# A change to a kernel

A Trainium2 kernel in raw Bass. Each change is traced through the code before it is run; then its result is given, and at the end why.

## The inputs

From the reference program:

~~~python
D_MODEL = 2048
BATCH = 1
SEQ = 256
DEPTH = 1
DEC_BATCH = 8
DEC_SEQ = 1
PAST_LEN = 2048
PAGE_SIZE = 128
D_MIX = D_MODEL
D_HGRN = D_MIX // 2
HGRN_DK = 128
HGRN_DV = 128
HGRN_HEADS = D_HGRN // HGRN_DV
D_FORGET = HGRN_HEADS * HGRN_DK
D_POOL = D_MIX - D_HGRN
POOL_WINDOWS = (2, 4, 8, 16)
N_POOL = len(POOL_WINDOWS)
D_PG = D_POOL // N_POOL
POOL_BUF = max(POOL_WINDOWS) - 1
D_IN = 2 * D_FORGET + 2 * D_HGRN + D_POOL
D_FF = -(-(8 * D_MODEL) // (3 * 256)) * 256
PLE_DIM = 256
CHUNK = 16
EPS = 1e-6
kernel_name = "hymba_hgrn2_multiscale_pool_decoder"
_drawn_inputs = setup_inputs
def setup_inputs(seed: int = 0) -> dict:
    key = jax.random.key(seed)
    ks = jax.random.split(key, 20)
    f32 = jnp.float32
    def nrm(k, shape, scale):
        return jax.random.normal(k, shape, f32) * scale
    def gain(k, shape):
        return 1.0 + 0.02 * jax.random.normal(k, shape, f32)
    return {
        'x_prompt': nrm(ks[0], (BATCH, SEQ, D_MODEL), 1.0),
        'x_sample': nrm(ks[1], (DEC_BATCH, DEC_SEQ, D_MODEL), 1.0),
        'state_hgrn': nrm(ks[2], (DEPTH, DEC_BATCH, HGRN_HEADS, HGRN_DK, HGRN_DV), 0.5),
        'state_pool': nrm(ks[3], (DEPTH, DEC_BATCH, POOL_BUF, D_POOL), 1.0),
        'p_prompt': nrm(ks[4], (DEPTH, BATCH, SEQ, PLE_DIM), 1.0),
        'p_sample': nrm(ks[5], (DEPTH, DEC_BATCH, DEC_SEQ, PLE_DIM), 1.0),
        'g_mix': gain(ks[6], (DEPTH, D_MODEL)),
        'w_in': nrm(ks[7], (DEPTH, D_MODEL, D_IN), D_MODEL ** -0.5),
        'lb_logits': nrm(ks[8], (DEPTH, D_FORGET), 0.5),
        'g_head': gain(ks[9], (DEPTH, HGRN_DV)),
        'w_pool': nrm(ks[10], (DEPTH, N_POOL, D_PG, D_PG), D_PG ** -0.5),
        'pool_scale': gain(ks[11], (DEPTH, D_POOL)),
        'w_out': nrm(ks[12], (DEPTH, D_MIX, D_MODEL), D_MIX ** -0.5),
        'g_ffn': gain(ks[13], (DEPTH, D_MODEL)),
        'w_gate_up': nrm(ks[14], (DEPTH, D_MODEL, 2 * D_FF), D_MODEL ** -0.5),
        'w_down': nrm(ks[15], (DEPTH, D_FF, D_MODEL), D_FF ** -0.5),
        'w_ple': nrm(ks[16], (DEPTH, PLE_DIM, D_MODEL), PLE_DIM ** -0.5),
        'g_ple': gain(ks[17], (DEPTH, D_MODEL)),
        'w_ple_gate': nrm(ks[18], (DEPTH, D_MODEL, D_MODEL), D_MODEL ** -0.5),
        'g_final': gain(ks[19], (D_MODEL,)),
    }
def setup_inputs(seed=0):
    import zlib
    import numpy as np
    out = dict(_drawn_inputs(seed))
    spreads = {}
    factors = {'g_head': 7.106, 'pool_scale': 5.444, 'g_ffn': 4.746, 'g_ple': 7.438, 'g_final': 2.91}
    for name, (base, spread) in spreads.items():
        noise = np.random.default_rng([zlib.crc32(name.encode()), seed]).standard_normal(out[name].shape)
        drawn = base * np.exp(spread * noise) if base else spread * noise
        out[name] = __import__('jax').numpy.asarray(drawn.astype(out[name].dtype))
    for name, factor in factors.items():
        out[name] = (out[name] * factor).astype(out[name].dtype)
    return out
~~~

## The kernel

This version passes the check below. Parts that the changes do not touch are left out, as marked.

~~~python
from contextlib import ExitStack
import numpy as np
import concourse.bass as bass
from concourse import mybir
ALU = mybir.AluOpType
ACT = mybir.ActivationFunctionType
F32 = mybir.dt.float32
F16 = mybir.dt.float16
U8 = mybir.dt.uint8
P = 128
D = 2048
KT = D // P
SEQ = 256
NSAMP = 8
TOK = SEQ + NSAMP
# ... lines 16 to 28 left out
TPG = COLS // P
RAW_SLOTS = 4
HL_SLOTS = 8
# ... lines 32 to 49 left out
                 narrow=False, by_block=False, tpg=TPG):
        self.dmas, self.narrow = dmas, narrow
        self.groups, self.bpg, self.closed, self.after_pad = groups, bpg, closed, after_pad
        self.vstep = vstep or bpg
        self.tpg = tpg
        self.b0 = prev.b_end if prev else 0
        self.v0 = prev.v_end if prev else 0
        self.t0 = prev.t_end if prev else 0
        self.a0 = prev.a_end if prev else 0
        self.l0 = list(prev.l_end) if prev else [0] * RAW_SLOTS
        self.b_end = self.b0 + groups * bpg
        self.v_end = self.v0 + groups * self.vstep
        closings = groups * (bpg if closed else 1)
        self.t_end = self.t0 + tpg * closings
        self.a_end = self.a0 + (0 if by_block else (TPG - 1) * (closings - narrow))
        self.per = [sum((self.v0 + j) % RAW_SLOTS == s for j in range(bpg)) for s in range(RAW_SLOTS)]
        self.l_end = [self.l0[s] + groups * self.per[s] * dmas for s in range(RAW_SLOTS)]
    def block(self, i, j):
        return i * self.bpg + (self.b0 + j)
    def raw_slot(self, j):
        return (self.v0 + j) % RAW_SLOTS
    def hl_slot(self, j, half=0):
        return (self.v0 + half * self.vstep + j) % HL_SLOTS
    def landed(self, i, j):
        s = self.raw_slot(j)
        own = sum(self.raw_slot(k) == s for k in range(j + 1))
        return i * (self.per[s] * self.dmas) + (self.l0[s] + own * self.dmas)
    def pad(self, i):
        return self.after_pad if isinstance(i, int) and i == 0 else self.vstep - self.bpg
    def raw_before(self, i, j):
        return RAW_SLOTS - (self.pad(i) if j < RAW_SLOTS - self.pad(i) else 0)
    def hl_before(self, i, j):
        return HL_SLOTS - (self.pad(i) if j < HL_SLOTS - self.pad(i) else 0)
    def tile(self, i, n, j=0):
        return (j * self.tpg if self.closed else i * self.tpg) + (self.t0 + n)
    def one_tile(self, i):
        return self.narrow and isinstance(i, int) and i == self.groups - 1
    def tile_done(self, i, n, j=0):
        if self.one_tile(i):
            return "used", self.block(i, 2 * n + 1) + 1
        if n == TPG - 1:
            return "used", self.block(i, j if self.closed else self.bpg - 1) + 1
        return "acc_done", (j if self.closed else i) * (TPG - 1) + (self.a0 + n + 1)
S_IN = Stage(None, 10, 8)
OUT_GROUPS = D // COLS
S_OUT_O, S_OUT_P = [], []
for _ in range(OUT_GROUPS - 1):
    S_OUT_O.append(Stage(S_OUT_O[-1] if S_OUT_O else S_IN, 1, 4))
S_POOL = Stage(S_OUT_O[-1], 1, 2, closed=True)
S_OUT_O.append(Stage(S_POOL, 1, 4))
for _ in range(OUT_GROUPS):
    S_OUT_P.append(Stage(S_OUT_P[-1] if S_OUT_P else S_OUT_O[-1], 1, 4))
S_PLE = Stage(S_OUT_P[-1], 1, 4, closed=True)
S_FFN0 = Stage(S_PLE, 1, 8, dmas=2)
S_FFN = Stage(S_FFN0, DFF // 256 - 1, 8, by_block=True)
S_DOWN = Stage(S_FFN, D // 256, FT // 4, vstep=FT // 4 + 1, by_block=True, tpg=2)
S_GATE = Stage(S_DOWN, 4, 8, after_pad=1, narrow=True)
NBLOCKS = S_GATE.b_end
SIG_FFN = 6 * TPG
SIG_GATE = SIG_FFN + 2 * (DFF // 256)
IN_COLS = (0, 2, 4, 1, 3, 5, 6, 7, 8, 9)
IN_KIND = ("q", "f", "v", "q", "f", "v", "g", "g", "u", "u")
IN_HALF = (0, 0, 0, 1, 1, 1, 0, 1, 0, 1)
IN_GATED = (0, 1, 3, 4, 6, 7)
IN_BLOCKS = S_IN.b_end
QUAD_AT = (17, 41)
SAMPLE_AT = (26, 38, 50, 58)
BUF_AT, U_LAST_AT, OSS_AT = 44, (73, 81), 71
RMS_AT, ROOT_AT, SAMPLE_ROOT_AT = 64, 65, 72
O_NORM_AT, O_MIX_AT, SAMPLE_MIX_AT = (66, 67, 69, 71), (68, 70, 72, 74), 75
WINDOW_AT = (75, 77, 82, 84)
PD_HI_AT, PD_LO_AT = 86, 88
X_TURN_AT, X_LOAD_AT, PT_AT, CONST_AT = 42, 16, 16, 8
X_FIRST = 27
VEC_K, EXP_K = 8, 10
FFN_SPLITS = (6, 9, 12)
HALF_T = TOK // 2
FAST_PAIRS = (0, 1)
NPAIRS = len(FAST_PAIRS)
DOWN_PAIRS = (2, 4, 6, 8)
# ... lines 130 to 136 stand in the diff
MIX_BLOCKS = [(S_IN, b // 8, b % 8) for b in range(IN_BLOCKS)]
MIX_BLOCKS += [(st, 0, j) for st in S_OUT_O[:-1] for j in range(4)]
POOL_AT = len(MIX_BLOCKS)
MIX_BLOCKS += [(S_POOL, 0, j) for j in range(2)]
MIX_BLOCKS += [(st, 0, j) for st in S_OUT_O[-1:] + S_OUT_P for j in range(4)]
MIX_END = len(MIX_BLOCKS)
MIX_BLOCKS += [(S_PLE, 0, j) for j in range(4)]
JOBS = [("xs", "dve"), ("xq", "dve"), ("vec", "dve")]
JOBS += [(f"n1_{k}", "dve") for k in range(KT)]
for _b in range(MIX_END):
    if _b == PT_AT:
        JOBS += [(f"pt_{k}", "dve") for k in range(2)]
    for _c in range(QUADS):
        _r = _b - QUAD_AT[_c]
        if _r == 0:
            JOBS += [(f"dg_{_c}_{a}", "dve") for a in range(2)]
        elif _r in range(2, 16, 2):
            JOBS += [(f"lv_{_c}_{_r // 2 - 1}", "dve")]
        elif _r in (9, 11):
            JOBS += [(f"vt_{2 * _c + (_r - 9) // 2}", "act")]
        elif _r == 16:
            JOBS += [(f"cr_{_c}", "act")]
        elif _r in (18, 19):
            JOBS += [(f"ks_{2 * _c + _r - 18}", "act")]
        elif _r in (20, 21):
            JOBS += [(f"o_{2 * _c + _r - 20}", "act")]
        elif _r == 22:
            JOBS += [(f"sf_{_c}", "act")]
    for _p in range(PAIRS):
        _r = _b - SAMPLE_AT[_p]
        if _r == 0:
            JOBS += [(f"kv_{_p}", "act")]
        elif _r in (2, 4):
            JOBS += [(f"ou_{_p}_{_r - 2 + j}", "dve") for j in range(2)]
        elif _r == 10:
            JOBS += [(f"os_{_p}", "dve")]
    if _b == BUF_AT:
        JOBS += [("sb", "dve")]
    if _b in U_LAST_AT:
        JOBS += [(f"ut_{U_LAST_AT.index(_b)}", "act")]
    if _b == OSS_AT:
        JOBS += [("oss", "dve")]
    if _b in O_MIX_AT:
        JOBS += [(f"ot_{O_MIX_AT.index(_b)}", "dve")]
JOBS += [("hs", "dve"), ("hb", "dve"), ("es", "dve")]
Y_GROUPS = (range(0, 4), range(4, 8), range(8, 12))
Y_AT = (1, 3, 5)
for _c in range(3):
    JOBS += [(f"yp_{_c}_0", "dve"), (f"yp_{_c}_1", "act")]
JOBS += [("ya", "dve"), ("yp_3_1", "act"), ("yq", "act"), ("yb", "dve"), ("yp_3_0", "act")]
Y_LATE, Y_CUT, Y_EARLY = 12 * P, 6 * P, 8 * P
LATE_TILES = (2, 3)
LATE_COLS, LAST_COLS = slice(P, TOK), slice(0, P)
SUMS_BEHIND, LAST_TURNS_BEHIND = 30, 8
JOB = {name: n for n, (name, _) in enumerate(JOBS)}
JOB_BANKS = 4
MASKS = P + 2 * (P - 2)
def job_value(name):
    return JOB[name] + 1
def drained_value(n):
    return sum(e == JOBS[n][1] for _, e in JOBS[:n + 1])
def drain_of(name):
    return JOBS[JOB[name]][1], drained_value(JOB[name])
def build(nc, io):
    with ExitStack() as ctx:
        def sb(name, shape, dt=F32):
            return ctx.enter_context(nc.sbuf_tensor(name, shape, dt))
        def sem(name):
            return ctx.enter_context(nc.semaphore(name))
        raw = sb("raw", [P, RAW_SLOTS, BLOCK_KT * COLS])
        hl = sb("hl", [P, 2, HL_SLOTS * BLOCK_KT * COLS], F16)
        hi, lo = (hl[:, n, :].rearrange("p (s c) -> p s c", s=HL_SLOTS) for n in range(2))
        nrm = sb("nrm", [P, KT * TOK])
        mix = sb("mix", [P, KT * TOK])
        xe = sb("xe", [P, 3 * D])
        big = sb("big", [P, 6 * HEADS * TOK])
        hid = sb("hid", [P, KT * TOK])
        n_hi = nrm[:, 0:KT * TOK // 2].bitcast(F16).rearrange("p (k t) -> p k t", t=TOK)
        n_lo = nrm[:, KT * TOK // 2:].bitcast(F16).rearrange("p (k t) -> p k t", t=TOK)
        m_hi = mix[:, 0:KT * TOK // 2].bitcast(F16).rearrange("p (k t) -> p k t", t=TOK)
# ... lines 217 to 308 left out
        idle16 = hi[:, HL_SLOTS - 1, 0:TOK]
        acc = ctx.enter_context(nc.psum_tensor("acc", [P, TPG, 512], F32))
        wrk = ctx.enter_context(nc.psum_tensor("wrk", [P, JOB_BANKS, 512], F32))
        es_bank = JOB["es"] % JOB_BANKS
        third = [wrk[:, (es_bank + n) % JOB_BANKS, :] for n in (1, 2)]
        class Sums:
            def __init__(self, half, last=False):
                self.pair = acc[:, 2 * half:2 * half + 2, 0:TOK]
                self.a, self.b, self.c = acc[:, 2 * half, :], acc[:, 2 * half + 1, :], third[half]
# ... lines 318 to 328 left out
        job_done = sem("job_done")
# ... lines 330 to 339 left out
        n_hi_ready, n_ready, n_odd = sem("n_hi_ready"), sem("n_ready"), sem("n_odd")
# ... lines 341 to 360 left out
        def y_bank(eng, name):
            eng.wait_ge(job_done, job_value(name))
            return wrk[:, JOB[name] % JOB_BANKS, :]
# ... lines 364 to 503 left out
        def _(act):
# ... lines 505 to 511 left out
            def gates(st, i, ns, c, j=0, reuse=False):
                for n in ns:
# ... lines 514 to 516 left out
                    if st is S_IN and IN_KIND[i] == "f":
                        head, tail, smp = pieces(gate_t[:, n, :])
                        nc.scalar.activation(head, acc[:, n, 0:P], ACT.Sigmoid, scale=c)
                        nc.scalar.activation(backwards(tail), acc[:, n, P:SEQ], ACT.Sigmoid, scale=c)
                        nc.scalar.activation(smp, acc[:, n, SEQ:TOK], ACT.Sigmoid, scale=c).then_inc(gate_ready, 1)
                        continue
                    nc.scalar.activation(gate_t[:, n, :], acc[:, n, 0:TOK], ACT.Sigmoid, scale=c).then_inc(gate_ready, 1)
# ... lines 524 to 561 left out
            for k in range(KT):
# ... lines 563 to 571 left out
                nc.scalar.activation(n_hi[:, k, 0:SEQ], wrk[:, JOB[f"n1_{k}"] % JOB_BANKS, 0:SEQ], ACT.Copy,
                                     scale=gm8[:, k:k + 1]).then_inc(n_hi_ready, 1)
            def evict_in(i):
# ... lines 575 to 580 left out
                for n in range(TPG):
                    wait_tile(act, S_IN, i, n)
                    if IN_KIND[i] == "v":
                        head, tail, smp = pieces(v_all[:, TPG * IN_HALF[i] + n, :])
                        nc.scalar.activation(head, acc[:, n, 0:P], ACT.Copy, scale=C_N)
                        nc.scalar.activation(backwards(tail), acc[:, n, P:SEQ], ACT.Copy, scale=C_N)
                        nc.scalar.activation(smp, acc[:, n, SEQ:TOK], ACT.Copy, scale=C_N).then_inc(acc_free, 1)
                        continue
                    nc.scalar.activation(dst[:, TPG * IN_HALF[i] + n, :], acc[:, n, 0:TOK], ACT.Copy, scale=C_N)\
# ... lines 590 to 604 left out
            def quad_part(c, r):
                if r in range(0, 14, 2):
                    pack_keys(c, r // 2)
                if r in (9, 11):
                    name = f"vt_{2 * c + (r - 9) // 2}"
                    wait_job(name)
                    nc.scalar.activation(v_tok[:, r - 9:r - 7], wrk[:, JOB[name] % JOB_BANKS, :]
                                         .rearrange("p (h a v) -> p h a v", h=2, a=2), ACT.Copy).then_inc(drained["act"], 1)
                elif r == 16:
                    wait_job(f"cr_{c}")
                    nc.scalar.activation(scores[:, 2], wrk[:, JOB[f"cr_{c}"] % JOB_BANKS, :]
                                         .rearrange("p (h t) -> p h t", h=4), ACT.Copy).then_inc(drained["act"], 1)
                elif r in (18, 19):
                    name = f"ks_{2 * c + r - 18}"
                    wait_job(name)
                    nc.scalar.activation(k_end_tok[:, 2 * r - 36:2 * r - 34], wrk[:, JOB[name] % JOB_BANKS, :]
                                         .rearrange("p (h a v) -> p h a v", h=2, a=2), ACT.Copy).then_inc(drained["act"], 1)
                elif r in (20, 21):
# ... lines 623 to 626 left out
                    o_ps = wrk[:, JOB[f"o_{p}"] % JOB_BANKS, :].rearrange("p (h a v) -> p h a v", h=2, a=2)
# ... lines 628 to 632 left out
                elif r == 22:
# ... lines 634 to 636 left out
                    nc.scalar.activation(s_final[:], wrk[:, JOB[f"sf_{c}"] % JOB_BANKS, :]
# ... lines 638 to 641 left out
            def sample_part(p, r):
                if r == 0:
# ... lines 644 to 646 left out
                    nc.scalar.activation(kv_smp, wrk[:, JOB[f"kv_{p}"] % JOB_BANKS, :].bitcast(F16)
# ... lines 648 to 659 left out
            def pooled(j):
                for n in range(TPG):
                    wait_tile(act, S_POOL, 0, n, j)
                    k = TPG * j + n
                    nc.scalar.activation(m_hi[:, 8 + k, :], acc[:, n, 0:TOK], ACT.Copy, scale=ps8[:, k:k + 1])\
# ... lines 665 to 670 left out
            for b in range(MIX_END):
# ... lines 672 to 684 left out
                if b in U_LAST_AT:
                    n = U_LAST_AT.index(b)
                    wait_job(f"ut_{n}")
                    nc.scalar.activation(u_last[:, n * 512:(n + 1) * 512],
                                         wrk[0:POOL_BUF + NSAMP, JOB[f"ut_{n}"] % JOB_BANKS, :], ACT.Copy)\
# ... lines 690 to 705 left out
            for j in range(4):
                if j < 3:
                    split(S_FFN0, 0, j)
                for n in range(TPG):
                    wait_tile(act, S_PLE, 0, n, j)
                    nc.scalar.activation(e_all[:, TPG * j + n, :], acc[:, n, 0:TOK], ACT.Copy, scale=C_N)\
# ... lines 712 to 729 left out
            def ffn_group(i, nxt, i_nxt):
# ... lines 731 to 735 left out
                for n in range(2):
                    nc.scalar.activation(gate_t[:, n, :], acc[:, n, 0:TOK], ACT.Sigmoid, scale=C_FFN).then_inc(gate_ready, 1)
# ... lines 738 to 781 left out
            def late_sigmoid(n, cols, value):
                act.wait_ge(tail_acc, value)
                src = acc[:, late_bank(n, cols), cols]
# ... lines 785 to 812 left out
        def _(dve):
# ... lines 814 to 857 left out
            def bank(name):
                return wrk[:, JOB[name] % JOB_BANKS, :]
            nc.vector.memset(idle16, 0.0).then_inc(idle_ready, 1)
# ... lines 861 to 945 left out
            def evict_in(i):
# ... lines 947 to 949 left out
                for n in range(TPG):
# ... lines 951 to 956 left out
                    elif IN_KIND[i] == "q":
                        head, tail, smp = pieces(q_all[:, k, :])
                        for dst, src, gate in zip((head, backwards(tail), smp), pieces(acc[:, n, :]), pieces(gate_t[:, n, :])):
                            last = stt(dst, src, C_N * QSCALE, gate, ALU.mult, ALU.mult)
                        last.then_inc(acc_free, 1)
                    else:
                        stt(sg_all[:, k, :], acc[:, n, 0:TOK], C_N, gate_t[:, n, :], ALU.mult, ALU.mult).then_inc(acc_free, 1)
# ... lines 964 to 1108 left out
            def pooled(j):
                for n in range(TPG):
                    k = TPG * j + n
                    dve.wait_ge(mix_hi, PAIRS + k + 1)
                    stt(m_lo[:, 8 + k, :], acc[:, n, 0:TOK], ps8[:, k:k + 1], m_hi[:, 8 + k, :],
                        ALU.mult, ALU.subtract).then_inc(acc_free, 1)
            def out_tiles(st, i):
                for n in range(TPG):
                    wait_tile(dve, st, 0, n)
                    h = h_all[:, i * TPG + n, :]
                    stt(h, acc[:, n, 0:TOK], C_N, h, ALU.mult, ALU.add).then_inc(acc_free, 1)
# ... lines 1120 to 1228 left out
            def gate_ffn(g):
                dve.wait_ge(gate_ready, g * 2 + (SIG_FFN + 2))
                stt(tg32[:], acc[:, 0:2, 0:TOK], C_FFN, gate_t[:, 0:2, :], ALU.mult, ALU.mult).then_inc(acc_free, 2)
            def evac_ffn0():
                gate_ffn(0)
                dve.wait_ge(acc_free, S_FFN0.tile(0, 2))
                for n in range(2):
                    wait_tile(dve, S_FFN0, 0, 2 + n)
                    last = stt(a32[:, n, :], acc[:, 2 + n, 0:TOK], C_FFN, tg32[:, n, :], ALU.mult, ALU.mult)
# ... lines 1238 to 1536 left out
            dve.wait_ge(tail_chain, 6)
            late_gain(3, slice(P, SEQ))
            tt(h_smp.rearrange("p (b k) -> p b k", k=KT), h_all[:, :, SEQ:TOK].rearrange("p k b -> p b k"),
               g_fin.unsqueeze(1).to_broadcast([P, NSAMP, KT]), ALU.mult).then_inc(hg_part, 1)
            late_rstd("ya", 7, 2, slice(1, 3), 1)
            dve.wait_ge(drained["act"], drain_of("yp_2_1")[1])
            scaled(1, slice(0, Y_EARLY))
            scaled(1, slice(Y_EARLY, Y_LATE))
            late_tile(2, LAST_COLS, 3, 8, True)
            late_gain(2, LAST_COLS)
            late_tile(3, LAST_COLS, 4, 12, False)
            late_gain(3, LAST_COLS)
            late_rstd("yb", 8, 1, slice(0, 1), 2)
            dve.wait_ge(drained["dve"], drain_of("yp_2_0")[1])
            scaled(0, slice(0, Y_CUT))
            scaled(0, slice(Y_CUT, Y_LATE))
        @block.tensor
        def _(pe):
            mm = nc.tensor.matmul
            def first_block(small):
                for kk in range(BLOCK_KT):
                    pe.wait_ge(drained["dve"], drain_of(f"n1_{kk}")[1])
                    for n in range(TPG):
                        out, cols = acc[:, n, 0:TOK], slice(kk * COLS + n * P, kk * COLS + (n + 1) * P)
                        mm(out, hi[:, 0, cols], n_hi[:, kk, :], start=kk == 0, stop=False)
                        mm(out, hi[:, 0, cols], n_lo[:, kk, :], start=False, stop=False)
                        last = mm(out, lo[:, 0, cols], n_hi[:, kk, :], start=False, stop=False)
                        if kk:
                            next(small, None)
                last.then_inc(used, 1)
                for _ in small:
                    pass
            def stream(st, i, x_hi, x_lo, ready=None, layout=None, sigmoid_frees=False, woven=None, blocks=None):
                for j in range(blocks or st.bpg):
                    pe.wait_ge(lo_done, st.block(i, j) + 1)
                    if ready:
                        ready(j)
                    small = woven(j) if woven else iter(())
                    narrow = st.one_tile(i)
                    if st is S_IN and j == 0 and i == 0:
                        first_block(small)
                        continue
                    for n in (j // 2,) if narrow else range(TPG):
                        if j == 0 or st.closed or (narrow and j % 2 == 0):
                            t = st.tile(i, n, j)
                            if st is S_IN and IN_KIND[i - 1] == "f":
                                pe.wait_ge(gate_ready, TPG * IN_GATED.index(i - 1) + n + 1)
                            elif sigmoid_frees:
                                pe.wait_ge(gate_ready, t - (S_GATE.t0 - SIG_GATE) - (TPG - 1))
                            elif not (isinstance(t, int) and t < TPG):
                                pe.wait_ge(acc_free, t - (TPG - 1))
                        out = acc[:, n, 0:TOK]
                        for kk in range(8 if narrow else BLOCK_KT):
                            at, kt = layout(j, n, kk) if layout else (kk * COLS + n * P, BLOCK_KT * j + kk)
                            if narrow:
                                at, kt = kk * P, 8 * (j % 2) + kk
                            wh = hi[:, st.hl_slot(j), at:at + P]
                            wl = lo[:, st.hl_slot(j), at:at + P]
                            first = kk == 0 and (j == 0 or st.closed)
                            final = kk == BLOCK_KT - 1 and (j == st.bpg - 1 or st.closed)
                            if narrow:
                                first, final = kk == 0 and j % 2 == 0, kk == 7 and j % 2 == 1
                            mm(out, wh, x_hi[:, kt, :], start=first, stop=False)
                            next(small, None)
                            mm(out, wh, x_lo[:, kt, :], start=False, stop=False)
                            next(small, None)
                            last = mm(out, wl, x_hi[:, kt, :], start=False, stop=final)
                            if narrow:
                                if kk == 7:
                                    last.then_inc(used, 1)
                            elif kk == BLOCK_KT - 1:
                                if n == TPG - 1:
                                    last.then_inc(used, 1)
                                elif final:
                                    last.then_inc(acc_done, 1)
                            next(small, None)
                    for _ in small:
                        pass
            def job(name):
                n = JOB[name]
                if n >= JOB_BANKS:
                    pe.wait_ge(drained[JOBS[n - JOB_BANKS][1]], drained_value(n - JOB_BANKS))
                return wrk[:, n % JOB_BANKS, :]
            def idle_matmuls(n):
                for _ in range(n):
                    mm(wrk[:, JOB_BANKS - 1, 0:TOK], idle16[:, 0:P], idle16, start=True, stop=True)
            pe.wait_ge(idle_ready, 1)
            idle_matmuls(IDLE_MMS[0])
            pe.wait_ge(id_in, 16)
            pe.wait_ge(x_in[2], 16)
            out = job("xs")
            for k in range(KT):
                last = nc.tensor.transpose(out[:, k * NSAMP:(k + 1) * NSAMP], x_smp[:, k * P:(k + 1) * P],
                                           ident[0:NSAMP, 0:NSAMP])
            last.then_inc(job_done, 1)
            idle_matmuls(IDLE_MMS[1])
            pe.wait_ge(const_ready, 1)
            pe.wait_ge(xq_ready, 1)
            mm(job("xq")[:, 0:NSAMP], ones[:], xs_ssq, start=True, stop=True).then_inc(job_done, 1)
            idle_matmuls(IDLE_MMS[2])
            pe.wait_ge(v_in, 16 * len(VEC_ROWS))
            nc.tensor.transpose(job("vec")[:, 0:NVEC], vec_rows, ident[0:NVEC, 0:NVEC]).then_inc(job_done, 1)
            idle_matmuls(IDLE_MMS[3])
            pe.wait_ge(mean_ready, 1)
            idle_matmuls(IDLE_MMS[4])
            pe.wait_ge(rs0_ready, 1)
            idle_matmuls(IDLE_MMS[5])
            def n_features(k):
                out = job(f"n1_{k}")
                if k % 4 == 0:
                    pe.wait_ge(xn_ready, 1 + k // 4)
                    pe.wait_ge(xn_act, 1 + k // 4)
                nc.tensor.transpose(out[:, 0:P], xn_tok[:, 0, k * P:(k + 1) * P], ident[:])
                yield
                nc.tensor.transpose(out[:, P:SEQ], xn_tok[:, 1, k * P:(k + 1) * P], ident[:]).then_inc(job_done, 1)
                yield
# ... lines 1653 to 1658 stand in the diff
                else:
                    pe.wait_ge(drained["dve"], drain_of(f"n1_{2 * j + 1}")[1])
            def first_jobs(j):
                for k in (2 * j + 4, 2 * j + 5):
                    if k < KT:
                        yield from n_features(k)
            stream(S_IN, 0, n_hi, n_lo, ready=first_ready, woven=first_jobs)
            def ple_features():
                pe.wait_ge(p_in, 32)
                outs = [job(f"pt_{k}") for k in range(2)]
                for k, out in enumerate(outs):
                    for a in range(2):
                        nc.tensor.transpose(out[:, a * P:(a + 1) * P], ple_tok[:, a, k * P:(k + 1) * P], ident[:])
                        yield
                for k, out in enumerate(outs):
                    nc.tensor.transpose(out[:, SEQ:TOK], ple_smp[:, k * P:(k + 1) * P], ident[0:NSAMP, 0:NSAMP])\
                        .then_inc(job_done, 1)
                yield
            def sample_kv(p):
                pe.wait_ge(kv4_ready, p // 2 + 1)
                out = job(f"kv_{p}").bitcast(F16)
                for n in range(8):
                    at = 16 * (p % 2) + 4 * (n % 4)
                    last = nc.tensor.transpose(out[:, n * P:(n + 1) * P],
                                               kv_wide[p // 2][:, n // 4, at:at + 4, :].rearrange("p c r -> p (c r)"),
                                               ident16[:])
                    if n == 7:
                        last.then_inc(job_done, 1)
                    yield
            def prompt_v(p):
                out = job(f"vt_{p}")
                for n in range(4):
                    last = nc.tensor.transpose(out[:, n * P:(n + 1) * P],
                                               v_all[:, 2 * p + n // 2, (n % 2) * P:(n % 2 + 1) * P], ident[:])
                    if n == 3:
                        last.then_inc(job_done, 1)
                    yield
            def outer(p, bs):
                if bs[0] == 0:
                    pe.wait_ge(drained["act"], drain_of(f"kv_{p}")[1])
                for bb in bs:
                    out = job(f"ou_{p}_{bb}")
                    rows = slice(32 * bb, 32 * bb + 4)
                    for n in range(4):
                        last = mm(out[:, n * P:(n + 1) * P], kv_smp[rows, 0, n // 2, n % 2, :],
                                  kv_smp[rows, 1, n // 2, n % 2, :], start=True, stop=True)
                    last.then_inc(job_done, 1)
            def diagonal(c):
                pe.wait_ge(acc_free, TPG * (3 * c + 2))
                for a in range(2):
                    out = job(f"dg_{c}_{a}")
                    for h in range(4):
                        s = slice(a * P, (a + 1) * P)
                        last = mm(out[:, h * P:(h + 1) * P], k_all[:, 4 * c + h, s], q_all[:, 4 * c + h, s],
                                  start=True, stop=True)
                        if h == 3:
                            last.then_inc(job_done, 1)
                        yield
            def level_scores(c, l):
                out = job(f"lv_{c}_{l}")
                pe.wait_ge(lev_ready, 16 * c + 1 + 2 * l)
                pe.wait_ge(packed, 7 * c + l + 1)
                size = 1 << l
                for h in range(4):
                    q = q_all[:, 4 * c + h, 0:SEQ]
                    right = bass.AP(q.tensor, q.offset + size, [list(q.ap[0]), [P - size, 2], [2 * size, P >> (l + 1)], [1, size]])
                    last = mm(out[:, h * P:(h + 1) * P].rearrange("p (a n k) -> p a n k", a=2, k=size), k_pack[:, h, :], right,
                              start=True, stop=True)
                    if h == 3:
                        last.then_inc(job_done, 1)
                    yield
            def cross_scores(c):
                out = job(f"cr_{c}")
                pe.wait_ge(lev_ready, 16 * c + 15)
                for h in range(4):
                    last = mm(out[:, h * P:(h + 1) * P], k_all[:, 4 * c + h, 0:P], q_all[:, 4 * c + h, P:SEQ],
                              start=True, stop=True)
                    if h == 3:
                        last.then_inc(job_done, 1)
                    yield
# ... lines 1739 to 1911 left out
            def ffn_block(i, j):
# ... lines 1913 to 1915 left out
                for m in range(2):
# ... lines 1917 to 1920 left out
                    out = acc[:, 2 * up + m, 0:TOK]
# ... lines 1922 to 2001 left out
            def late_pass(n, cols, small):
                out = acc[:, late_bank(n, cols), cols]
# ... lines 2004 to 2101 left out
~~~

## The check

Each version is built for the chip and then run in the instruction-level simulator with its race detector on. The run must end, and the outputs must be finite and agree with the reference within bounds. A version can fail by a data race, a semaphore race, a deadlock, NaN or inf, wrong values, a read of memory that it has not written, or a refusal by the build. The simulator fills memory that was never written with NaN and refuses most reads of bytes that still belong to an earlier tile.

## Change 1, to the kernel above

~~~diff
--- before.py
+++ after.py
@@ -130,7 +130,7 @@
 DOWN_T = ((0, 8), (8, 10), (10, 12), (12, 13), (13, 14), (14, 15), (15, 16))
 T_SOON, T_LATE = (1, 3), (0, 2, 4, 5, 6)
 DOWN_SUMS = 3 * len(DOWN_PAIRS)
-IDLE_MMS = (37, 9, 2, 10, 6, 3)
+IDLE_MMS = (41, 10, 3, 11, 10, 6, 8)
 HALF_D = D // 2
 EARLY_SPLITS = (2, 4, 6, 8, 10, 12, 14)
 X_SCALED = 4
@@ -1653,6 +1653,7 @@
             for k in range(4):
                 for _ in n_features(k):
                     pass
+            idle_matmuls(IDLE_MMS[6])
             def first_ready(j):
                 if j == 0:
                     pe.wait_ge(ns_ready, 1)
~~~

### Trace

1. Hunk by hunk.
 - Hunk 1: `IDLE_MMS` grows from 6 entries to 7. The counts at indices 0 to 5 go from 37, 9, 2, 10, 6, 3 to 41, 10, 3, 11, 10, 6, and index 6 is 8. The calls touch PSUM `wrk` bank 3, columns 0:264, and SBUF `idle16`.
 - Hunk 2: `idle_matmuls(IDLE_MMS[6])` is added on the tensor queue, after `for k in range(4): for _ in n_features(k): pass` and before `def first_ready`. It touches the same bank and operand. No semaphore is added.

2. Larger counts at indices 0 to 5. Each call issues `mm(wrk[:, JOB_BANKS - 1, 0:TOK], idle16[:, 0:P], idle16, start=True, stop=True)`. `JOB_BANKS` is 4, so the bank is 3. `JOBS` begins xs=0, xq=1, vec=2, n1_0=3, n1_1=4, n1_2=5, n1_3=6, n1_4=7. Job n uses `wrk[:, n % JOB_BANKS, :]`, which gives banks 0, 1, 2, 3, 0, 1, 2, 3. Do the old idle calls meet live data? Up to index 5 only jobs 0, 1 and 2 have been issued, on banks 0, 1 and 2. Bank 3 holds nothing anyone reads, so the larger counts leave the job data alone. The output fits one bank: 264 fp32 is 1056 bytes of 2048. Operands are fp16 SBUF, K=128, M=128, N=264, which is legal.

3. Index 6 exists, since the tuple has seven entries. The new call increments nothing, so no later semaphore value shifts. A deadlock does not arise from it.

4. What does bank 3 hold at the new call? Trips of the loop before it:
 - k=0: `out = job("n1_0")`, n=3. `if n >= JOB_BANKS` is false, so no drain wait. Waits are `xn_ready >= 1` and `xn_act >= 1`. Two transposes write bank 3, columns 0:128 and 128:256, and the second increments `job_done` to 4.
 - k=1: n=4, waits for the drain of job 0 (`xs`), writes bank 0.
 - k=2: n=5, waits for the drain of job 1 (`xq`), writes bank 1.
 - k=3: n=6, waits for the drain of job 2 (`vec`), writes bank 2, `job_done` reaches 7.
 At the new call, bank 3 holds the transposed features of n1_0.

5. Who reads that bank? Scalar: `nc.scalar.activation(n_hi[:, k, 0:SEQ], wrk[:, JOB[f"n1_{k}"] % JOB_BANKS, 0:SEQ], ACT.Copy, scale=gm8[:, k:k + 1]).then_inc(n_hi_ready, 1)`. For k=0 this reads bank 3, columns 0:256. `JOBS` also names "dve" as the final drainer of n1_0; its reading line is left out, but the ScalarE read alone suffices.

6. Is there an order between that read and the idle writes? The tensor queue's waits since n1_0 are drains of jobs 0, 1 and 2, all older than n1_0. The wait that would protect bank 3 is for n1_4: n=7 gives `pe.wait_ge(drained[JOBS[3][1]], drained_value(3))`, i.e. dve at 4. That wait is in `job("n1_4")`, reached through `first_jobs(0)` inside `stream`, after the new call. `first_block` waits for `drain_of("n1_0")` too, also later. The new call carries no wait at all. Could the drain of `vec` imply the drain of n1_0? No: `drained_value(2)` is 3, and n1_0's drain is the fourth dve one. The suspicion stands.

7. The consequence on the chip. PE can issue the eight idle matmuls straight after n1_3's transposes, while ScalarE reads bank 3 on the strength of `job_done`. The Trainium skill's PSUM page states that a TensorE write and a ScalarE read on one bank and quadrant at once is a `PSUM_COLLISION`, unarbitrated. All four quadrants are written. Even without simultaneous access, a read after the idle write would take zeros, since `idle16` is memset to 0.0. Both are the same unordered pair.

8. The operand `idle16` is `hi[:, HL_SLOTS - 1, 0:TOK]`, slot 7. Block 7 of `S_IN` has `hl_slot(7)` = 7, so its split overwrites these bytes. Whether that split waits for something beyond the old last idle call sits in left-out lines, so this second possible race stays undecided.

9. Could finite wrong values come first? If the idle matmuls beat the drain, feature tile 0 becomes zeros and outputs go wrong, but the race detector sees the unordered write and read of bank 3 regardless of the timing. Nothing makes NaN: zero operands give zeros. Forecast: a data race between the added idle matmuls and the ScalarE drain of n1_0 in `wrk` bank 3. Wrong values rank second, and the undecided slot 7 race third.

Verdict before the run: it fails with a data race (chance of passing: 3 in 100).

### Result

The version failed with a data race.

~~~text
PsumBankConflict: PSUM bank conflict (core 0): Activation READ(wrk) and the earlier PE WRITE(wrk) both use PSUM bank 7, partitions 0-31, and nothing orders them: the earlier instruction is PE instruction #115 and engine Activation is only synchronized with PE instructions through #101.
Prior Instruction I-4876 :  PE Matmult out=[dt.float32@wrk_set+1536:[[2048, 128], [1, 264]]] in=[dt.float16@hl_set+7168:[[16384, 128], [1, 264]], dt.float16@hl_set+7168:[[16384, 128], [1, 128]]] start_tensor_calc=True stop_tensor_calc=True tile_size=(128, 128) tile_position=(0, 0) 
Current Instruction I-775 : ACT Activation wait:S[job_done]>=4 out=[dt.float16@nrm_set:[[8448, 128], [1, 256]]] in=[dt.float32@wrk_set+1536:[[2048, 128], [1, 256]], 0, dt.float32@gm8_set:[[16, 128], [1, 1]], 0] func=ActivationFunctionType.Copy  update:S[n_hi_ready]++1
~~~

## Trying a fix

Steps 4 to 6 found it: Activation I-775, waiting `job_done` >= 4, reads n1_0 from `wrk` bank 3 (the message's bank 7), and Matmult I-4876, PE #115 from `idle_matmuls(IDLE_MMS[6])`, writes it. Repair: make that call wait for n1_0's drain, as `job("n1_4")` does.

~~~diff
--- before.py
+++ after.py
@@ -1654,4 +1654,5 @@
                 for _ in n_features(k):
                     pass
+            pe.wait_ge(drained["dve"], drain_of("n1_0")[1])
             idle_matmuls(IDLE_MMS[6])
             def first_ready(j):
~~~

The wait asks dve for 4, the value on which `job("n1_4")` already reuses bank 3, so it should cover the ScalarE read too. `first_block` needs the same drain before any later job, so no deadlock cycle appears. All eight idle matmuls stay. The open risk is `idle16` in slot 7: block 7's split likely follows later n1 jobs, which order it behind the added calls, but those lines are left out. Chance of passing: 90 in 100.

The patched version passed the check.

The run confirms that waiting for `n1_0`'s drain orders the ScalarE read before the added matmuls; the patched version was not run on a chip. The VectorE line that drains `n1_0` is left out, so that its increment comes after the ScalarE read cannot be read from the printed code and rests on the passing run. The patch cures the fault and keeps all eight matmuls, but gives up their overlap with that drain. The new counts at indices 0 to 5 passed together with it. The order that the try expected for slot 7 was a guess at left-out lines; the run reported no race there.

## Why change 1 failed

The Trainium skill's PSUM page gives the deciding rule: two engines on one bank and quadrant need ordering. Before the change every idle call ran before `n1_0` filled the bank, and the bank's next writer, `job("n1_4")`, waits for the drain. A chip could be harmed, since nothing orders the two: a collision gives error status and mostly wrong reads, and a read after the idle write finds zeros from `idle16`. Not run on a chip.

The trace in hindsight. The forecast was right. Steps 4 to 6 decided it, by finding that the drain waits issued so far cover only jobs 0 to 2 while `n1_0` still sits in bank 3. Step 8 rested on left-out lines and left open whether the split of block 7 could overwrite `idle16` in slot 7. The patched version keeps that operand and the same eight matmuls, now behind one more wait, and the simulator reported no race there; the chip's behaviour is not run. The zero feature tile of steps 7 and 9 is not run either.

To carry over. When filler matmuls into a scratch PSUM bank are added at a later point, recount which job owns that bank there and check that every read of its data is ordered before them, for example by a wait on its drain earlier on the tensor queue.
